# A change to a kernel

A Trainium2 kernel in Tile. Each change is traced through the code before it is run; then its result is given, and at the end why.

## The inputs

From the reference program:

~~~python
D_MODEL = 1024
BATCH = 1
SEQ = 1024
DEPTH = 2
DEC_BATCH = 8
DEC_SEQ = 1
PAST_LEN = 2048
PAGE_SIZE = 128
F32 = jnp.float32
EPS = 1e-6
N_EVEN = (DEPTH + 1) // 2
N_ODD = DEPTH // 2
GDN_HEADS = 4
GDN_DK = 128
GDN_DV = 128
GDN_CONV = 4
GDN_CHUNK = 64
GDN_QKV = GDN_HEADS * (2 * GDN_DK + GDN_DV)
SWA_GROUPS = ((128, 1), (512, 4), (2048, 16))
N_SWA_GROUPS = 3
SWA_HEADS = 4
SWA_HD = 128
SWA_GW = SWA_HEADS * SWA_HD
LRU_WIDTH = D_MODEL
LRU_BLOCKS = 4
LRU_BW = LRU_WIDTH // LRU_BLOCKS
LRU_CONV = 4
LRU_C = 8.0
MEM_LEN = 256
MEM_HEADS = 4
MEM_HD = 128
MEM_W = MEM_HEADS * MEM_HD
EVEN_SIZES = (GDN_QKV, GDN_HEADS * GDN_DV, GDN_HEADS, GDN_HEADS,
              3 * N_SWA_GROUPS * SWA_GW, SWA_GW, MEM_W, MEM_W)
EVEN_IN = sum(EVEN_SIZES)
EVEN_MIX = GDN_HEADS * GDN_DV + SWA_GW + MEM_W
ODD_SIZES = (LRU_WIDTH, LRU_WIDTH, MEM_W, MEM_W)
ODD_IN = sum(ODD_SIZES)
ODD_MIX = LRU_WIDTH + MEM_W
kernel_name = 'hybrid_gdn_dilated_rglru_mem_decoder_step'
~~~

The reference program's inputs, by name, type and shape:

~~~text
x_prompt: float32 [1, 1024, 1024]
x_sample: float32 [8, 1, 1024]
state_gdn: float32 [1, 8, 4, 128, 128]
state_gdn_conv: float32 [1, 8, 3, 1536]
cache_swa1: float32 [1, 8, 128, 2, 4, 128]
cache_swa2: float32 [1, 8, 512, 2, 4, 128]
cache_swa3: float32 [1, 8, 2048, 2, 4, 128]
state_lru: float32 [1, 8, 1024]
state_lru_conv: float32 [1, 8, 3, 1024]
cache_mem: float32 [2, 8, 256, 2, 4, 128]
mem_prompt: float32 [1, 256, 1024]
norm_pre: float32 [2, 1024]
norm_post: float32 [2, 1024]
mem_norm: float32 [2, 1024]
w_mem_kv: float32 [2, 1024, 1024]
w_in_even: float32 [1, 1024, 8200]
w_out_even: float32 [1, 1536, 1024]
gdn_conv_w: float32 [1, 4, 1536]
gdn_a_log: float32 [1, 4]
gdn_dt_bias: float32 [1, 4]
gdn_norm: float32 [1, 128]
w_in_odd: float32 [1, 1024, 3072]
w_out_odd: float32 [1, 1536, 1024]
lru_conv_w: float32 [1, 4, 1024]
lru_conv_b: float32 [1, 1024]
lru_wa: float32 [1, 4, 256, 256]
lru_ba: float32 [1, 4, 256]
lru_wx: float32 [1, 4, 256, 256]
lru_bx: float32 [1, 4, 256]
lru_lambda: float32 [1, 1024]
~~~

## The kernel

This version passes the check below. Parts that the changes do not touch are left out, as marked.

~~~python
from contextlib import ExitStack, nullcontext
import numpy as np
import concourse.bass as bass
from concourse import mybir
F32 = mybir.dt.float32
F32R = mybir.dt.float32r
I32 = mybir.dt.int32
AF = mybir.ActivationFunctionType
ALU = mybir.AluOpType
AX = mybir.AxisListType
PSUM = bass.MemoryType.PSUM
DRAM = bass.MemoryType.DRAM
P = 128
NT = 1032
CH = ((0, 352), (352, 336), (688, 344))
CW = 352
# ... lines 17 to 52 left out
def body(ctx, tc, I, O):
    nc = tc.nc
    V, S, G, T = nc.vector, nc.scalar, nc.gpsimd, nc.tensor
    cst = ctx.enter_context(tc.tile_pool(name="cst", bufs=1))
    wp = ctx.enter_context(tc.tile_pool(name="wp", bufs=3))
    dr = ctx.enter_context(tc.tile_pool(name="dr", bufs=1, space=DRAM))
# ... lines 59 to 64 left out
            banks[k] = es.enter_context(tc.tile_pool(name="ps" + k, bufs=v, space=PSUM, reuse_waits="tile"))
# ... lines 66 to 69 left out
    nc.scalar.dma_start(out=cs, in_=I["cst"])
    nc.scalar.dma_start(out=vec, in_=I["vecs"])
# ... lines 72 to 95 left out
    for g in range(3):
        n = (LEN[g] - 1) * 1024
        parts = (1, 2, 8)[g]
        for b in range(8):
            a = I[f"cache_swa{g + 1}"][0, b].rearrange("l c h d -> (l c h d)")[1024:]
# ... lines 101 to 127 left out
    def mm3(ps, w, x, pace=None, mid=()):
        last = len(w) - 1
        for k, ((wh, wl), (xh, xl)) in enumerate(zip(w, x)):
            if k in mid:
                tick()
            with tc.issue_after(pace.pop(0)) if pace else nullcontext():
                T.matmul(ps, wh, xh, start=k == 0, stop=False)
                T.matmul(ps, wh, xl, start=False, stop=False)
                T.matmul(ps, wl, xh, start=False, stop=k == last)
    def proj(aps, x, name, drain, chunks=(0, 1, 2), pace=None):
        w = load_w(aps, name)
        def run(chunks):
            for ci in chunks:
                c0 = CH[ci][0]
                n = x[ci][0][0].shape[1]
                ps = banks["p"].tile([P, 512], F32, name=f"{name}p{ci}", tag="pp")
                mm3(ps[:, :n], w, x[ci], pace)
                drain(ci, c0, n, ps[:, :n])
                tick()
        run(chunks)
        return lambda: run([c for c in (0, 1, 2) if c not in chunks])
    def at_once(steps):
        while True:
            try:
# ... lines 152 to 158 stand in the diff
        x, y, t = (pool.tile([P, nb], F32, name=f"{name}{i}", tag=f"tr{i}{nb}", bufs=2) for i in "xyt")
        for b in range(nb):
            o = min(b * P, n - P)
            for k, sq in enumerate(sqs):
                T.matmul(cols[:, b:b + 1], sq[:, o:o + P], ones[:, 0:1], start=k == 0, stop=k == len(sqs) - 1)
        V.tensor_scalar(x, cols[:, :nb], scale, EPS, op0=ALU.mult, op1=ALU.add)
        rsqrt(y, x, t)
        dg = pool.tile([P, CW], F32, name=f"{name}d", tag="dg", bufs=1)
# ... lines 167 to 177 stand in the diff
            S.activation(sq[:, :n], xc[k], AF.Square)
            if k % 2:
# ... lines 180 to 187 stand in the diff
            V.scalar_tensor_tensor(hf[:, :n], xc[k], vc(gname, gi * 8 + k), rs, ALU.mult, ALU.mult)
            hi, lo = outs[k]
            S.copy(hi, hf[:, :n])
            (V if k % 2 else G).tensor_tensor(lo, hf[:, :n], hi, ALU.subtract)
    lanes = {}
    pinned = (mybir.EngineType.PE, mybir.EngineType.DVE, mybir.EngineType.Activation,
              mybir.EngineType.Pool, mybir.EngineType.SP)
    def start(lane, gen, lag=0):
        lanes.setdefault(lane, []).append([gen, lag])
    def tick():
        for lane in list(lanes):
            if not lanes[lane]:
                continue
            j = lanes[lane][0]
            if j[1] > 0:
                j[1] -= 1
                continue
            last = {}
            for i in reversed(nc.cur_bb.bb.instructions):
                if i.engine in pinned and i.engine not in last:
                    last[i.engine] = i
                    if len(last) == len(pinned):
                        break
            with ExitStack() as after:
                for ins in last.values():
# ... lines 213 to 217 left out
    def drain_lanes(*names):
        while any(lanes.get(n) for n in names):
            tick()
    kts, vts = {}, {}
    x1d = dr.tile([P, 8, NT], F32, name="x1d")
    mixd = {l: dr.tile([P, 12, 1024], F32, name=f"mixd{l}") for l in range(2)}
# ... lines 224 to 228 left out
    def mem_split(l, k, src, hi, lo):
        g = vc("nmem", l * 8 + k)
        S.activation(hi, src, AF.Copy, scale=g)
        V.scalar_tensor_tensor(lo, src, g, hi, ALU.mult, ALU.subtract)
    def mem_norm(pool):
# ... lines 234 to 236 left out
        for i in range(2):
            c = 8 // 2
            nc.sync.dma_start(out=xm[:, i * c:i * c + c], in_=I["memT"][:, i * c:i * c + c])
        for k in range(8):
            mem_split(0, k, xm[:, k, :], mh[:, k, :], ml[:, k, :])
        rs = pool.tile([P, 256], F32, name="mrs0")
        V.tensor_copy(rs, at_once(chan_rstd(pool, [xm[:, k, :] for k in range(8)], 256, "mr")))
        nc.scalar.dma_start(out=rsd, in_=rs)
        return [[(mh[:, k, :], ml[:, k, :]) for k in range(8)]], rs
    def mem_scaled(pool):
        rs = pool.tile([P, 512], F32, name="mrs1", tag="mpt", bufs=2)
        nc.sync.dma_start(out=rs[:, :256], in_=rsd)
        for i in range(2):
            t = pool.tile([P, 4, 256], F32, name=f"mss{i}", tag="pm", bufs=2)
            nc.sync.dma_start(out=t, in_=I["memT"][:, i * 4:i * 4 + 4])
            G.tensor_tensor(t, t, rs[:, None, :256].broadcast_to([P, 4, 256]), ALU.mult)
# ... lines 253 to 263 left out
    def mem_kv(l, mem, pool, part=None):
        outs, rs = mem
        def put(dst, ps):
            if rs is None:
                S.copy(dst, ps)
            else:
                V.tensor_tensor(dst, ps, rs, ALU.mult)
# ... lines 271 to 274 left out
        for h in range(4 if part != 1 else 0):
            def dk(ci, c0, n, ps, h=h):
                put(kt[:, h, :], ps)
            proj([I["wmem"][l, h]], outs, f"mk{l}{h}", dk, chunks=(0,))
        if part != 1:
            nc.scalar.dma_start(out=O["memk"][l], in_=kt)
        for h in range(4 if part != 0 else 0):
# ... lines 282 to 284 left out
            proj([I["wmem"][l, 4 + h]], outs, f"mv{l}{h}", dv, chunks=(0,))
            nc.scalar.dma_start(out=O["memv"][l, :, h, :], in_=vf)
            def turn(h=h, vf=vf):
                pt = ptile(f"mvt{l}{h}")
                for b in range(2):
                    T.transpose(pt[:, b * P:(b + 1) * P], vf[:, b * P:(b + 1) * P], ident)
                V.tensor_copy(vt[:, :, h, :], pt[:, :256].rearrange("p (b d) -> p b d", b=2))
                return
                yield
            at_once(turn())
    def silu_drain(pool, dst, dst_s, name):
        def f(ci, c0, n, ps):
            th = pool.tile([P, CW], F32, name=f"{name}t{ci}", tag="th", bufs=2)
            S.activation(th[:, :n], ps, AF.Tanh, scale=0.5)
# ... lines 299 to 303 left out
    def mem_attend(pool, l, h, q, gate, mix, tags=("pm", "mpt")):
        kt, vt = kts[l], vts[l]
        nm = pool.tile([P, 8], F32, name=f"nm{l}{h}", tag="nm", bufs=2)
        lt = pool.tile([P, 8], F32, name=f"lt{l}{h}", tag="lt", bufs=2)
        for half in range(2):
            pr = pool.tile([P, 4, 256], F32, name=f"pm{l}{h}{half}", tag=tags[0], bufs=1 if l or tags[0] != "pm" else 2)
            for b2 in range(2):
                ps = ptile(f"ms{l}{h}{half}{b2}")
                b0 = half * 4 + b2 * 2
                for b in range(2):
                    T.matmul(ps[:, b * 256:(b + 1) * 256], q[:, (b0 + b) * P:(b0 + b + 1) * P],
                             kt[:, h, :], start=True, stop=True)
                V.tensor_reduce(nm[:, b0:b0 + 2], ps.rearrange("p (b k) -> p b k", b=2),
                                axis=AX.X, op=ALU.max, negate=True)
                V.tensor_scalar(nm[:, b0:b0 + 2], nm[:, b0:b0 + 2], SC, None, op0=ALU.mult)
                for b in range(2):
                    S.activation(pr[:, b2 * 2 + b, :], ps[:, b * 256:(b + 1) * 256], AF.Exp,
                                 bias=nm[:, b0 + b:b0 + b + 1], scale=SC,
                                 accum_out=lt[:, b0 + b:b0 + b + 1])
            hs = slice(half * 4, half * 4 + 4)
            V.reciprocal(lt[:, hs], lt[:, hs])
            for b in range(4):
                V.tensor_scalar(pr[:, b, :], pr[:, b, :], lt[:, half * 4 + b:half * 4 + b + 1],
                                0.5, op0=ALU.mult, op1=ALU.mult)
            yield 1
            sts = []
            for kb in range(2):
                pt = ptile(f"mt{l}{h}{half}{kb}")
                for b in range(4):
                    T.transpose(pt[:, b * P:(b + 1) * P], pr[:, b, kb * P:(kb + 1) * P], ident)
                st = pool.tile([P, 512], F32, name=f"mpt{l}{h}{half}{kb}", tag=tags[1], bufs=2)
                V.tensor_copy(st, pt)
                sts.append(st)
            yield 1
            po = ptile(f"mo{l}{h}{half}")
            for kb in range(2):
                T.matmul(po, vt[:, kb, h, :], sts[kb], start=kb == 0, stop=kb == 1)
            V.tensor_tensor(mix[:, half * 512:(half + 1) * 512], po,
                            gate[:, half * 512:(half + 1) * 512], ALU.mult)
    def cached(pool, rows, pieces, nrow, gate, mix, name, kvb=3, lag=1):
        rows()
        yield 1
# ... lines 346 to 352 left out
        yield 3
        sc = pool.tile([P, ng, nrow], F32, name=f"{name}sc", tag="csc", bufs=2)
        vts = []
        for g, (qb, _, vload) in enumerate(pieces):
# ... lines 357 to 359 left out
            yield 1
# ... lines 361 to 367 left out
        yield lag
        ps = ctile(f"{name}mx")
# ... lines 370 to 376 left out
        yield lag
        ps = ctile(f"{name}my")
        T.matmul(ps[:, 0:1], mq, ones[0:1, 0:1], start=True, stop=True)
        V.tensor_scalar(sm[:, 1:2], ps[:, 0:1], SC, None, op0=ALU.mult)
        S.activation(sc, sc, AF.Exp, bias=sm[:, 1:2], scale=SC, accum_out=sm[:, 2:3])
        yield 1
        op = pool.tile([P, ng, P], F32, name=f"{name}op", tag="cop", bufs=1)
        for g, vt in enumerate(vts):
            G.tensor_tensor(vt, vt, sc[:, g, :, None].broadcast_to([P, nrow, P]), ALU.mult)
            V.tensor_reduce(op[:, g], vt.rearrange("p r d -> p d r"), axis=AX.X, op=ALU.add)
            yield 1
        yield lag
# ... lines 389 to 396 left out
        ps = ctile(f"{name}t")
        T.transpose(ps[:nrows, :P], cols, ident)
        rows = pool.tile([nrows, P], F32, name=f"{name}r", tag=f"rows{nrows}", bufs=2)
        S.copy(rows, ps[:nrows, :P])
        nc.sync.dma_start(out=scr, in_=rows)
        return rows
    def bcast_rows(pool, scr, name, tag):
        qb = pool.tile([P, P], F32, name=name, tag=tag, bufs=3)
        nc.sync.dma_start(out=qb, in_=scr[:, None, :].broadcast_to([8, 16, P]))
        return qb
    qms = [cst.tile([P, 4, 8], F32, name=f"qms{l}") for l in range(2)]
    gms = [cst.tile([P, 4, 8], F32, name=f"gms{l}") for l in range(2)]
    mixs = [cst.tile([P, 12, 8], F32, name=f"mixs{l}") for l in range(2)]
    def mem_cached(pool, l, h):
        scr = dr.tile([8, P], F32, name=f"qmd{l}{h}")
        src = I["cache_mem"][l].rearrange("b (j r) c h d -> (b j) r c h d", r=16)
        def load(i, c):
            return lambda t: nc.scalar.dma_start(out=t, in_=src[:, i * 8:i * 8 + 8, c, h, :])
        def pieces():
# ... lines 416 to 422 stand in the diff
            S.copy(q[:, c0:c0 + npr], ps[:, :npr])
            if npr < n:
                S.copy(qms[l][:, h, :], ps[:, npr:n])
        return proj([wq], x, f"wq{l}{h}", dq, chunks)
    def mem_gate(pool, l, h, x, wg, tag="gm", bufs=1):
        gt = pool.tile([P, 1024], F32, name=f"gm{l}{h}", tag=tag, bufs=bufs)
        proj([wg], x, f"wg{l}{h}", silu_drain(pool, gt, gms[l][:, h, :], f"gm{l}{h}"))
        return gt
    def mem_branch(pool, l, h, gt, q):
        mix = pool.tile([P, 1024], F32, name=f"mm{l}{h}", tag="mm")
        at_once(mem_attend(pool, l, h, q, gt, mix))
        nc.scalar.dma_start(out=mixd[l][:, 8 + h, :], in_=mix)
        return mix
    ahead = {}
    def swa_qkv(h, g, c, x, t, pace=None):
        dil = DIL[g]
        def d(ci, c0, n, ps):
            npr = n - 8 if ci == 2 else n
# ... lines 441 to 448 left out
        proj([I["we"][16 + (c * 3 + g) * 4 + h]], x, f"ws{h}{g}{c}", d, pace=pace)
    def swa_gate(h, x, pool, gt):
        proj([I["we"][52 + h]], x, f"wb{h}", silu_drain(pool, gt, sgs[:, h, :], f"sg{h}"))
    def swa_ahead(pool, x, key, pace=None):
        name = "pa" + "".join(map(str, key))
        t = pool.tile([P, 1024], F32, name=name, tag=("qm", "gm", "mm")[len(ahead) % 3])
        if len(key) == 1:
            swa_gate(key[0], x, pool, t)
        else:
            swa_qkv(*key, x, t, pace)
        ahead[key] = dr.tile([P, 1024], F32, name=name + "d")
        nc.scalar.dma_start(out=ahead[key], in_=t)
# ... lines 461 to 464 left out
    def gate_weights(pool):
        wb = pool.tile([P, 8, 8], F32, name="wb")
        nc.scalar.dma_start(out=wb, in_=I["wba"])
        V.tensor_copy(wbh, wb)
        V.tensor_tensor(wbl, wb, wbh, ALU.subtract)
    def even_gdn(x, prep, sprep):
        with ExitStack() as es:
            gp = pool(es, "gp")
            me = pool(es, "me")
            def mem_head(h):
                q = me.tile([P, 1024], F32, name=f"qm0{h}", tag="qm")
                mem_query(0, h, x, I["we"][56 + h], q)
                mem_branch(me, 0, h, mem_gate(me, 0, h, x, I["we"][60 + h]), q)
# ... lines 478 to 482 left out
            nc.scalar.dma_start(out=cst_s[:, 0:3], in_=I["gcs"])
# ... lines 484 to 490 left out
            for ci, (c0, n) in enumerate(CH):
                ps = banks["p"].tile([P, 512], F32, name=f"bap{ci}", tag="pp")
                mm3(ps[0:8, :n], [(wbh[:, k, :], wbl[:, k, :]) for k in range(8)], x[ci])
# ... lines 494 to 502 left out
            S.activation(sm3(0), bac[:, 0:4, :], AF.Tanh, scale=0.5)
# ... lines 504 to 506 left out
            S.activation(sm(2), sm(2), AF.Exp, scale=-1.0)
# ... lines 508 to 543 left out
            def conv_tile(ti, name, tag, t1=t1, bufs=2):
# ... lines 545 to 548 left out
                proj([I["we"][ti]], x, f"wg{ti}", d)
                G.tensor_copy(gpre[:, ti, :], pre[:, 1027:1035])
                G.tensor_copy(gcp[:, ti, :], pre[:, 1024:1027])
                acc = t1.tile([P, 1024], F32, name=f"acc{ti}", tag="acc", bufs=1)
                S.activation(acc, pre[:, 0:1024], AF.Copy, scale=vc("gconv", ti * 4))
                for j in range(1, 4):
                    V.scalar_tensor_tensor(acc, pre[:, j:j + 1024], vc("gconv", ti * 4 + j), acc,
                                           ALU.mult, ALU.add)
                out = t1.tile([P, 1024], F32, name=name, tag=tag, bufs=bufs)
                S.activation(out, acc, AF.Tanh, scale=0.5)
                V.scalar_tensor_tensor(out, out, 1.0, acc, ALU.add, ALU.mult)
# ... lines 560 to 577 left out
            def values(h):
                vr = conv_tile(8 + h, f"vr{h}", "vr", bufs=1)
                vtok = t1.tile([P, 1024], F32, name=f"vtok{h}", tag="ktok", bufs=2)
                for half in range(2):
                    ps = ptile(f"vt{h}{half}")
                    for b in range(4):
                        bb = half * 4 + b
                        T.transpose(ps[:, b * P:(b + 1) * P], vr[:, bb * P:(bb + 1) * P], ident)
                        S.activation(vtok[:, bb * P:(bb + 1) * P], ps[:, b * P:(b + 1) * P], AF.Copy,
                                     scale=sm3(HBETA)[:, h, bb:bb + 1])
# ... lines 588 to 645 left out
            def inverse():
# ... lines 647 to 653 left out
                yield 5
                for i in range(1, 32):
# ... lines 656 to 659 left out
                    if i in (9, 14, 18, 21, 24, 26, 28, 30):
                        yield 1
# ... lines 662 to 667 left out
            def sample():
# ... lines 669 to 678 left out
                S.activation(sc2, sc, AF.Tanh, scale=0.5)
                V.scalar_tensor_tensor(sc, sc2, 1.0, sc, ALU.add, ALU.mult)
                V.tensor_tensor(sc2, sc, sc, ALU.mult)
                yield 1
# ... lines 683 to 693 left out
                for b in range(8):
                    t = t3p.tile([P, 4, P], F32, name=f"gst{b}")
                    nc.scalar.dma_start(out=t, in_=I["state_gdn"][0, b].rearrange("h k v -> k h v"))
                    sts.append(t)
                yield 2
# ... lines 699 to 718 left out
                yield 2
# ... lines 720 to 735 left out
                for b in range(8):
                    yield 1
# ... lines 738 to 742 left out
                    for h in range(4):
                        S.activation(st[:, h, :], st[:, h, :], AF.Copy, scale=brow[:, 1, h, b:b + 1])
# ... lines 745 to 747 left out
                yield 1
# ... lines 749 to 754 left out
            q0 = me.tile([P, 1024], F32, name="qm00", tag="qm")
            mem_query(0, 0, x, I["we"][56], q0)
            g0 = mem_gate(me, 0, 0, x, I["we"][60])
            def attend0():
                mix = me.tile([P, 1024], F32, name="mm00", tag="mm")
                yield from mem_attend(me, 0, 0, q0, g0, mix)
                nc.scalar.dma_start(out=mixd[0][:, 8, :], in_=mix)
            start("attend", attend0())
            for key in ((0,), (0, 1, 0), (0, 0, 0),):
                swa_ahead(t3p, x, key)
            drain_lanes("sample", "attend", "inverse")
            mem_scaled(me)
# ... lines 767 to 772 left out
            def chain(h):
# ... lines 774 to 830 left out
                for b in range(8):
# ... lines 832 to 843 left out
                    if Sx is not None:
                        T.matmul(ps[:, 256:384], aqt[2][:, b], Sx, start=True, stop=True)
                        S.activation(ot[:, b], ps[:, 256:384], AF.Copy, scale=sm3(EGC)[:, h, b:b + 1])
# ... lines 847 to 859 left out
            def gate(h):
                z = zp.tile([P, 1024], F32, name=f"gz{h}", tag="gz", bufs=1)
                zs = zp.tile([P, 8], F32, name=f"gzs{h}", tag="gzs", bufs=1)
                proj([I["we"][12 + h]], x, f"wz{h}", silu_drain(zp, z, zs, f"gz{h}"))
                return z, zs
            def finish(h, ot, z, zs):
                for half in range(2):
                    ps = ptile(f"gf{h}{half}")
                    for b in range(4):
                        bb = half * 4 + b
                        V.tensor_scalar(ot[:, bb], ot[:, bb], sm3(OS)[:, h, bb:bb + 1], None, op0=ALU.mult)
                        T.transpose(ps[:, b * P:(b + 1) * P], ot[:, bb], ident)
                    hs = slice(half * 512, half * 512 + 512)
                    V.scalar_tensor_tensor(z[:, hs], ps, gnh, z[:, hs], ALU.mult, ALU.mult)
                V.scalar_tensor_tensor(mixs[0][:, h, :], os_[:, h], gnh, zs, ALU.mult, ALU.mult)
                nc.scalar.dma_start(out=mixd[0][:, h, :], in_=z)
            prev = None
            for h in range(4):
                with tc.high_priority(offset=HP):
# ... lines 879 to 889 stand in the diff
                swa_ahead(me, x, key, pace)
            finish(*prev)
    def even_swa(x, sh0, sxa, order):
        with ExitStack() as es:
            ca = pool(es, "ca")
            sp = pool(es, "sp")
            def then(lane, gen):
                start(lane, gen)
                return
                yield
            def group(h, g, raw, ml, nums):
                q, k, v = raw
                vt = sp.tile([P, 8, P], F32, name=f"svt{h}{g}", tag="svt", bufs=1)
                for half in range(2):
                    ps = ptile(f"svp{h}{g}{half}")
                    for b in range(4):
                        bb = half * 4 + b
                        T.transpose(ps[:, b * P:(b + 1) * P], v[:, bb * P:(bb + 1) * P], ident)
                    V.tensor_copy(vt[:, half * 4:half * 4 + 4], ps.rearrange("p (b d) -> p b d", b=4))
                pr = sp.tile([P, 8, 256], F32, name=f"spr{h}{g}", tag="spr", bufs=1)
                nm = sp.tile([P, 8], F32, name=f"snm{h}{g}", tag="snm", bufs=2)
                prevs = [g == 0 and bb > 0 or g == 1 and bb % 2 == 1 for bb in range(8)]
                for b2 in range(4):
                    if b2 % 2 == 0:
                        yield 1
                    ps = ptile(f"ss{h}{g}{b2}")
                    for b in range(2):
# ... lines 917 to 922 left out
                        V.tensor_tensor_reduce(pr[:, bb, :w], po, mask, 1.0, NEG, ALU.add, ALU.max,
# ... lines 924 to 926 left out
                    for b in range(2):
                        bb = b2 * 2 + b
                        w = 256 if prevs[bb] else P
                        S.activation(pr[:, bb, :w], pr[:, bb, :w], AF.Exp, bias=nm[:, bb:bb + 1], scale=SC,
                                     accum_out=ml[:, 1, g, bb:bb + 1])
                yield 1
                num = sp.tile([P, 1024], F32, name=f"snum{h}{g}", tag="snum", bufs=3)
                nums.append(num)
                for half in range(2):
                    parts = []
                    for b2 in (half * 2, half * 2 + 1):
# ... lines 938 to 940 left out
                        for bb in (b2 * 2, b2 * 2 + 1):
                            nn = 2 if prevs[bb] else 1
                            for j in range(nn):
                                T.transpose(tr[:, w:w + P], pr[:, bb, j * P:(j + 1) * P], ident)
                                cols.append((bb, bb - (nn - 1 - j), w, j == 0, j == nn - 1))
                                w += P
                        pt = sp.tile([P, 512], F32, name=f"spt{h}{g}{b2}", tag="spt", bufs=2)
                        S.copy(pt[:, :w], tr[:, :w])
                        parts.append((pt, cols))
                    yield 1
                    po = ptile(f"so{h}{g}{half}")
                    for pt, cols in parts:
                        for bb, kb, o, st, sp_ in cols:
                            T.matmul(po[:, (bb % 4) * P:(bb % 4 + 1) * P], vt[:, kb, :], pt[:, o:o + P],
                                     start=st, stop=sp_)
                    S.copy(num[:, half * 512:(half + 1) * 512], po)
            def combine(h, ml, nums, done, gt=None):
                ps = ptile(f"slt{h}")
                T.transpose(ps[0:48, :P], ml.rearrange("p i g b -> p (i g b)"), ident)
                rows = sp.tile([48, P], F32, name=f"srow{h}", tag="srow", bufs=1)
# ... lines 961 to 963 left out
                yield 1
                al = sp.tile([8, 2, 3, P], F32, name=f"al{h}", tag="al", bufs=1)
# ... lines 966 to 973 left out
                yield 2
                nat = {g: lambda t, g=g: t.rearrange("b (r n) -> b n r", r=DIL[g]) for g in (1, 2)}
                w2 = {g: lambda t, g=g: t.rearrange("b (n r) -> b n r", r=DIL[g]) for g in (1, 2)}
                mm = sp.tile([8, 2, P], F32, name=f"smm{h}", tag="smm", bufs=1)
                f = sp.tile([8, 3, P], F32, name=f"sf{h}", tag="sf", bufs=1)
# ... lines 979 to 983 left out
                S.activation(f, f, AF.Exp, scale=SC)
# ... lines 985 to 992 left out
                yield 1
                fbs = []
                if gt is None:
                    gt = sp.tile([P, 1024], F32, name=f"sg{h}", tag="sg")
                    nc.sync.dma_start(out=gt, in_=ahead[h,])
                for g in range(3):
                    if g == 2:
                        yield 1
                    fb = sp.tile([P, 1024], F32, name=f"sfb{h}{g}", tag="sfb", bufs=2)
                    nc.sync.dma_start(out=fb, in_=fd[g][None, :].broadcast_to([P, 1024]))
                    fbs.append(fb)
                    if g == 1:
                        yield 2
# ... lines 1006 to 1016 left out
            def put(h, acc):
                nc.scalar.dma_start(out=mixd[0][:, 4 + h, :], in_=acc)
            last = {}
            for h in range(4):
                ml = sp.tile([P, 2, 3, 8], F32, name=f"sml{h}", tag="sml", bufs=2)
                nums = []
                for g in range(3):
                    raw = []
                    for c in range(3):
                        t = sp.tile([P, 1024], F32, name=f"sw{h}{g}{c}", tag="qkv", bufs=5)
                        if (h, g, c) in ahead:
                            nc.sync.dma_start(out=t, in_=ahead[h, g, c])
                            tick()
                        else:
                            swa_qkv(h, g, c, x, t)
                        raw.append(t)
                    for c, t in ((0, raw[1]), (1, raw[2])):
                        if g == 0:
                            nc.sync.dma_start(out=O["sw1p"][h, c], in_=t[:, 896:1024])
                        elif g == 1:
                            nc.sync.dma_start(out=O["sw2p"][h, c],
                                              in_=t[:, :1024].rearrange("p (r n) -> p r n", r=4)[:, :, 128:256])
                        else:
                            nc.sync.dma_start(out=O["sw3p"][h, c], in_=t[:, :1024])
                    start("group", group(h, g, raw, ml, nums))
                    if g == 2:
                        done = (lambda acc, h=h: put(h, acc)) if h < 3 else (lambda acc: last.update(acc=acc))
                        if h == 3:
# ... lines 1045 to 1051 stand in the diff
            qm = sp.tile([P, 1024], F32, name="qm03", tag="qkv", bufs=5)
            mem_query(0, 3, x, I["we"][59], qm)
# ... lines 1054 to 1068 stand in the diff
    def swa_cached(pool, l, h):
        scr = dr.tile([3, 3, 8, P], F32, name=f"sqd{h}")
        def rows():
            r = token_rows(pool, sqkv[:, h].rearrange("p c g b -> p (c g b)"), 72,
                           scr.rearrange("c g b d -> (c g b) d"), f"sr{h}")
            for g in range(3):
                for c in range(2):
                    r0 = ((c + 1) * 3 + g) * 8
                    nc.scalar.dma_start(out=O[f"sw{g + 1}s"][:, LEN[g] - 1, c, h, :], in_=r[r0:r0 + 8, :])
        def pieces():
            res = []
            for g in range(3):
                src = I[f"cache_swa{g + 1}"][0].rearrange("b (j r s) c h d -> (b j) r s c h d", r=8, s=DIL[g])
                def load(c, g=g, src=src):
                    def f(t):
                        nc.scalar.dma_start(out=t[:, 0:8, :], in_=src[:, :, 0, c, h, :])
                        G.memset(t[:, 8, :], 0.0)
                        nc.scalar.dma_start(out=t[0:P:16, 8, :], in_=scr[1 + c, g])
                    return f
                qb = bcast_rows(pool, scr[0, g], f"sqb{h}{g}", "cqb")
                res.append((qb, load(0), load(1)))
            return res
        return cached(pool, rows, pieces, 9, sgs[:, h, :], mixs[0][:, 4 + h, :], f"sc{h}", lag=2 if h == 3 else 1)
    def odd(x, sh1, eo, sxa, order):
        with ExitStack() as es:
            lp = pool(es, "lp")
            ca = pool(es, "ca1")
            qs, gs = {}, {}
            def query(h, chunks=(0, 1, 2)):
                qs[h] = eo.tile([P, 1024], F32, name=f"qm1{h}", tag="qm")
                return mem_query(1, h, x, I["wo"][16 + h], qs[h], chunks)
            def attend(h):
                at_once(mem_attend(lp, 1, h, qs[h], gs[h], gs[h]))
                nc.scalar.dma_start(out=mixd[1][:, 8 + h, :], in_=gs[h])
# ... lines 1103 to 1108 left out
            S.activation(e8, n8, AF.Exp, scale=-1.0)
# ... lines 1110 to 1124 left out
            nc.scalar.dma_start(out=cs4[:, 0:3], in_=I["lcs"])
            h0 = lp.tile([P, 8, 8], F32, name="lh0")
            nc.scalar.dma_start(out=h0, in_=I["lru0"])
# ... lines 1128 to 1132 left out
            def conv_in(n, m, chunks=(0, 1, 2)):
# ... lines 1134 to 1138 left out
                return pre, proj([I["wo"][ti]], x, f"wx{ti}", d, chunks)
            def conv(n, m, begun=None):
# ... lines 1141 to 1145 left out
                acc = lp.tile([P, NT], F32, name=f"lacc{ti}", tag="acc", bufs=2)
                V.tensor_scalar(acc[:, :1024], pre[:, 0:1024], vc("lconv", ti * 4), vc("lconvb", ti),
                                op0=ALU.mult, op1=ALU.add)
                for j in range(1, 4):
                    V.scalar_tensor_tensor(acc[:, :1024], pre[:, j:j + 1024], vc("lconv", ti * 4 + j),
                                           acc[:, :1024], ALU.mult, ALU.add)
                V.tensor_scalar(acc[:, 1024:], cs4[:, 0, ti], vc("lconv", ti * 4), vc("lconvb", ti),
                                op0=ALU.mult, op1=ALU.add)
                for j in range(1, 4):
                    V.scalar_tensor_tensor(acc[:, 1024:], cs4[:, j, ti], vc("lconv", ti * 4 + j),
                                           acc[:, 1024:], ALU.mult, ALU.add)
                hi = lp.tile([P, NT], F32R, name=f"lxh{ti}", tag="lxh", bufs=2)
                lo = lp.tile([P, NT], F32R, name=f"lxl{ti}", tag="lxl", bufs=2)
                S.copy(hi, acc)
                G.tensor_tensor(lo, acc, hi, ALU.subtract)
                xcs[n].append((acc, hi, lo))
            def gate(n, m):
                ti = n * 2 + m
                gt = lp.tile([P, NT], F32, name=f"lgt{ti}", tag="lgt", bufs=2)
                proj([I["wo"][8 + ti]], x, f"wgo{ti}", silu_drain(lp, gt, gt[:, 1024:], f"lgt{ti}"))
                gts[n].append(gt)
            def recur(n, m, wl):
                ti = n * 2 + m
                xs = [[(hi[:, c0:c0 + nn], lo[:, c0:c0 + nn]) for _, hi, lo in xcs[n]] for c0, nn in CH]
                acc = xcs[n][m][0]
                tr = lp.tile([P, NT], F32, name=f"ltr{ti}", tag="tr", bufs=2)
                tx = lp.tile([P, NT], F32, name=f"ltx{ti}", tag="tx", bufs=1)
                for w, dst in ((0, tr), (1, tx)):
                    ww = [wl[w * 4 + k * 2 + m] for k in range(2)]
                    for ci, (c0, nn) in enumerate(CH):
                        ps = banks["p"].tile([P, 512], F32, name=f"lg{ti}{w}{ci}", tag="pp")
                        mm3(ps[:, :nn], ww, xs[ci])
                        S.activation(dst[:, c0:c0 + nn], ps[:, :nn], AF.Tanh, scale=0.5,
# ... lines 1179 to 1181 left out
                V.scalar_tensor_tensor(tx, tx, 1.0, acc, ALU.add, ALU.mult)
                a = lp.tile([P, NT], F32, name=f"la{ti}", tag="la", bufs=1)
                S.activation(a, tr, AF.Exp, scale=-1.0)
                S.activation(tr, tr, AF.Tanh, scale=0.5)
# ... lines 1186 to 1188 left out
                hh = acc
# ... lines 1190 to 1196 left out
                G.tensor_copy(mixs[1][:, ti, :], gt[:, 1024:])
                nc.scalar.dma_start(out=mixd[1][:, ti, :], in_=gt[:, :1024])
            wl = None
            for n in range(4):
# ... lines 1201 to 1214 left out
                if n < 3:
                    gate(n, 0)
                    gs[n] = mem_gate(lp, 1, n, x, I["wo"][20 + n])
                    attend(n)
                    gate(n, 1)
                    wl = load_w([I["wlru"][n]], f"wl{n}")
                    recur(n, 0, wl)
                    start("cached", mem_cached(ca, 1, n))
                else:
                    gs[n] = mem_gate(lp, 1, n, x, I["wo"][20 + n])
                    wl = load_w([I["wlru"][n]], f"wl{n}")
                    attend(3)
# ... lines 1227 to 1229 left out
                    drain_lanes("cached")
                    sh1.close()
                    xa = mix_tiles(1, sxa)
                    w0 = out_weights(1, 0, "a")
                    for k in range(6):
                        mix_load(1, xa, k)
                    for k in (8, 9, 10):
                        mix_load(1, xa, k)
                    mix_put(xa, 11, gs[3])
                    mix_put(xa, 6, gts[3][0])
                    mix_put(xa, 7, gts[3][1])
# ... lines 1241 to 1244 left out
        return xa, w0
    CA = CH[0][1] + CH[1][1]
    CB = CH[2][1]
    def mix_tiles(l, stack):
        pl = pool(stack, f"mxa{l}", "right")
        return {k: (pl.tile([P, CA], F32R, name=f"mah{l}{k}"), pl.tile([P, CA], F32R, name=f"mal{l}{k}"))
                for k in range(12)}
    def mix_put(xa, k, src):
        hi, lo = xa[k]
        S.copy(hi, src[:, :CA])
        V.tensor_tensor(lo, src[:, :CA], hi, ALU.subtract)
    def mix_load(l, xa, k):
        mf = wp.tile([P, NT], F32, name=f"mf{l}{k}", tag="w")
        nc.sync.dma_start(out=mf[:, :CA], in_=mixd[l][:, k, :CA])
        mix_put(xa, k, mf)
    def out_weights(l, m, tag):
        return load_w([I["wout"][l, m, 0], I["wout"][l, m, 1]], f"wo{l}{m}{tag}", V)
    def out_layer(l, xa, xa_stack, order, late, w0):
        with ExitStack() as so:
# ... lines 1264 to 1266 left out
            ca = pool(sc, f"cz{l}")
            xb = {}
            xs = [[tuple(t[:, c0:c0 + n] for t in xa[k]) for k in order] for c0, n in CH[:2]]
            y = {}
            if l == 0:
                split_banks(p=4, a=1, c=3)
            def drain(ci, m, ps, n):
                if m == 0:
                    y[ci] = (yp.tile([P, 8, CW], F32, name=f"y{l}{ci}", tag="y", bufs=3),
                             yp.tile([P, CW], F32, name=f"ya{l}{ci}", tag="ya", bufs=2))
                t, acc = y[ci]
                S.copy(t[:, m, :n], ps)
                if m == 0:
                    S.activation(acc[:, :n], ps, AF.Square)
                else:
                    sq = yp.tile([P, CW], F32, name=f"ysq{l}{ci}{m}", tag="ysq", bufs=2 if l else 1)
                    S.activation(sq[:, :n], ps, AF.Square)
                    V.tensor_tensor(acc[:, :n], acc[:, :n], sq[:, :n], ALU.add)
            def one(m, cis, xx, tag, w=None):
                w = w or out_weights(l, m, tag)
                w = [w[k] for k in order]
# ... lines 1288 to 1294 stand in the diff
                mf = wp.tile([P, NT], F32, name=f"mg{l}{k}", tag="w")
                nc.sync.dma_start(out=mf[:, :CB - 8], in_=mixd[l][:, k, CA:])
                G.tensor_copy(mf[:, CB - 8:CB], mixs[l][:, k, :])
                hi, lo = (pb.tile([P, CB], F32R, name=f"mb{i}{l}{k}", tag=f"mb{i}{len(xb)}") for i in "hl")
                S.copy(hi, mf[:, :CB])
                V.tensor_tensor(lo, mf[:, :CB], hi, ALU.subtract)
                xb[k] = (hi[:, :], lo[:, :])
            for f in late:
                start("cached", f(ca))
            for m in range(8):
                one(m, (0, 1), xs, "a", None if m else w0)
                if m == 7:
                    drain_lanes("cached")
                if 2 <= m < 8:
                    for k in order[2 * (m - 2):2 * (m - 2) + 2]:
                        tail(k)
            xa_stack.close()
            sc.close()
            nst = ExitStack()
            h1 = new_h(pool(nst, "h1", "right"), 1, (0, 1)) if l == 0 else None
            eo = pool(nst, "eo", "right") if l == 0 else None
            sx = ExitStack()
            xp = pool(sx, f"xr{l}", "right")
            np_ = pool(so, f"np{l}")
            def residual(ci):
                c0, n = CH[ci]
                res = []
                for i in range(0, 8, 2):
                    t = xp.tile([P, 2, CW], F32, name=f"xr{l}{ci}{i}", tag="xr", bufs=12 if l else 4)
                    nc.sync.dma_start(out=t[:, :, :n], in_=(I["xT"] if l == 0 else x1d)[:, i:i + 2, c0:c0 + n])
                    res += [t[:, j, :n] for j in range(2)]
                return res
            def chain(ci, xr):
                c0, n = CH[ci]
                t, acc = y[ci]
                yk = [t[:, k, :n] for k in range(8)]
                rs = yield from tok_rstd(np_, [acc], n, 1.0 / 1024.0, f"po{l}{ci}", ptile if l else ctile)
                for k in range(8):
                    V.scalar_tensor_tensor(yk[k], yk[k], vc("npost", l * 8 + k), rs, ALU.mult, ALU.mult)
# ... lines 1334 to 1340 stand in the diff
                    norm_split(np_, yk, n, "npre", 1, rs, h1[ci], f"hn{ci}", 2)
                else:
                    for i in range(0, 8, 2):
                        nc.sync.dma_start(out=O["yT"][:, i:i + 2, c0:c0 + n], in_=t[:, i:i + 2, :n])
            xr = {}
            for m in range(8):
                if m in (0, 1):
                    xr[m] = residual(m)
                    start(f"norm{m}", chain(m, xr[m]))
                if m == 5:
                    xr[2] = residual(2)
                one(m, (2,), {2: [xb[k] for k in order]}, "b")
            drain_lanes("norm0", "norm1")
            if l == 0:
                start("norm2", chain(2, xr[2]))
                tick()
                mem_kv(1, mem_reload(pb), np_)
                drain_lanes("norm2")
            else:
# ... lines 1360 to 1367 left out
    with ExitStack() as st:
        n0 = pool(st, "n0")
        mk0 = mem_norm(n0)
        def x_rstd(ci):
            c0, n = CH[ci]
            xc = n0.tile([P, 8, CW], F32, name=f"x0{ci}", tag="xc", bufs=3)
            for i in (0, 4):
                with ExitStack() as after:
                    if ci == 2:
                        after.enter_context(tc.issue_after(w_loads[5]))
                    nc.sync.dma_start(out=xc[:, i:i + 4, :n], in_=I["xT"][:, i:i + 4, c0:c0 + n])
            xk = [xc[:, k, :n] for k in range(8)]
            return xk, at_once(chan_rstd(n0, xk, n, f"r0{ci}"))
        def x_norm(ci, xk, rs):
            norm_split(n0, xk, CH[ci][1], "npre", 0, rs, h0[ci], f"n0{ci}", 4)
        r0 = x_rstd(0)
        mem_kv(0, mk0, n0, 0)
        x_norm(0, *r0)
        r1 = x_rstd(1)
        mem_kv(0, mk0, n0, 1)
        r2 = x_rstd(2)
        x_norm(1, *r1)
        x_norm(2, *r2)
        gate_weights(n0)
# ... lines 1392 to 1402 stand in the diff
    split_banks(p=4, a=3, c=1)
    bulk_on[0] = True
    order = [0, 1, 2, 3, 4, 5, 8, 9, 10, 11, 6, 7]
    xa, w0 = odd(h1, sh1, eo, sxa, order)
    assert not bulk
    bulk_on[0] = False
    late = [lambda ca, h=h: mem_cached(ca, 1, h) for h in (3,)]
    out_layer(1, xa, sxa, order, late, w0)
_OUTS = {
    "yT": (P, 8, NT), "gdn_p": (4, P, P), "gdn_s": (8, 4, P, P), "gcp": (P, 12, 3), "gcs": (P, 3, 12, 8),
    "sw1p": (4, 2, P, P), "sw2p": (4, 2, P, 4, P), "sw3p": (4, 2, P, 1024),
    "sw1s": (8, 128, 2, 4, P), "sw2s": (8, 512, 2, 4, P), "sw3s": (8, 2048, 2, 4, P),
    "lru_p": (P, 8), "lru_s": (P, 8, 8), "lcp": (P, 8, 3), "lcs": (P, 3, 8, 8),
    "memk": (2, P, 4, 256), "memv": (2, P, 4, 256),
}
def _pack(x):
    a = {k: np.asarray(v) for k, v in x.items()}
    def chan(t):
# ... lines 1421 to 1443 left out
    we = tiles(a["w_in_even"][0], cols, 8)[:, 0]
# ... lines 1445 to 1447 left out
    xx = np.concatenate([a["x_prompt"][0], a["x_sample"][:, 0]], 0)
    d = {
        "cst": _consts(), "vecs": vec, "xT": chan(xx), "memT": chan(a["mem_prompt"][0]),
        "wmem": np.stack([tiles(a["w_mem_kv"][l], np.arange(1024), 8)[:, 0] for l in range(2)]),
        "we": we, "wba": wba, "wout": wout,
# ... lines 1453 to 1482 left out
def kernel(**inputs):
    import concourse.bacc as bacc
    import concourse.tile as tile
    from concourse.bass_utils import run_bass_kernel_spmd
    arrays = _pack(inputs)
    nc = bacc.Bacc("TRN2", target_bir_lowering=False, num_devices=1)
    I = {n: nc.dram_tensor(n, v.shape, mybir.dt.from_np(v.dtype), kind="ExternalInput").ap()
         for n, v in arrays.items()}
    O = {n: nc.dram_tensor("o_" + n, s, F32, kind="ExternalOutput").ap() for n, s in _OUTS.items()}
    with tile.TileContext(nc, schedule_with_timeline_sim=True) as tc, ExitStack() as ctx:
        body(ctx, tc, I, O)
    r = run_bass_kernel_spmd(nc, [arrays], core_ids=[0])
    return _unpack({n: r.results[0]["o_" + n] for n in _OUTS})
~~~

## The check

Each version is built for the chip and then run in the instruction-level simulator with its race detector on. The run must end, and the outputs must be finite and agree with the reference within bounds. A version can fail by a data race, a semaphore race, a deadlock, NaN or inf, wrong values, a read of memory that it has not written, or a refusal by the build. The simulator fills memory that was never written with NaN and refuses most reads of bytes that still belong to an earlier tile. Tile gives a tile its slot at its first write; tiles of one tag take their slots in the order in which the code first writes them, while other ready work may be reordered; a deadlock over slots is found when the kernel is built. The race detector takes semaphore waits and drains, with what follows from them, as order. Queue order serves between TensorE's matmuls and transposes, except in the row-tile case below; on another engine it does not order a compute instruction's write after an earlier compute instruction's read, whatever the distance. It also counts as data races, when nothing orders them, two engines on one PSUM bank and 32-partition quadrant, reads included; two matmuls from different row tiles of one tiling mode into one bank and quadrant; and two Pool instructions in which different Q7 cores both read or both write the same 16 partitions, the cores being counted from each operand's start partition. A wait on an engine's compute instruction covers its earlier compute instructions. Most reads of SBUF or PSUM bytes last written under another tensor's name are refused, padding included.

## Change 1, to the kernel above

~~~diff
--- before.py
+++ after.py
@@ -152,7 +152,7 @@
                 next(steps)
             except StopIteration as e:
                 return e.value
-    def tok_rstd(pool, sqs, n, scale, name, pt=None):
+    def tok_rstd(pool, sqs, n, scale, name, pt=None, lag=1):
         nb = -(-n // P)
         pt = pt or ctile
         cols = pt(f"{name}c")
@@ -167,11 +167,11 @@
         for b in range(nb):
             o, w = b * P, min(P, n - b * P)
             V.tensor_scalar(dg[:, o:o + w], ident[:, P - w:], y[:, b:b + 1], None, op0=ALU.mult)
-        yield 1
+        yield lag
         bc = pt(f"{name}b")
         T.matmul(bc[:, :n], ones, dg[:, :n], start=True, stop=True)
         return bc[:, :n]
-    def chan_rstd(pool, xc, n, name):
+    def chan_rstd(pool, xc, n, name, lags=(1, 1)):
         sqs = []
         for k in range(8):
             sq = pool.tile([P, CW], F32, name=f"{name}sq{k}", tag=f"sq{k % 2}", bufs=1 if k % 2 else 4)
@@ -180,8 +180,8 @@
                 V.tensor_tensor(sqs[-1][:, :n], sqs[-1][:, :n], sq[:, :n], ALU.add)
             else:
                 sqs.append(sq)
-        yield 1
-        return (yield from tok_rstd(pool, sqs, n, 1.0 / 1024.0, name))
+        yield lags[0]
+        return (yield from tok_rstd(pool, sqs, n, 1.0 / 1024.0, name, lag=lags[1]))
     def norm_split(pool, xc, n, gname, gi, rs, outs, name, hb=2):
         for k in range(8):
             hf = pool.tile([P, CW], F32, name=f"{name}hf{k}", tag="hf", bufs=hb)
@@ -416,7 +416,7 @@
             qb = bcast_rows(pool, scr, f"mqb{l}{h}", "cqb")
             return [(qb, load(i, 0), load(i, 1)) for i in range(2)]
         return cached(pool, lambda: token_rows(pool, qms[l][:, h, :], 8, scr, f"mq{l}{h}"), pieces, 8,
-                      gms[l][:, h, :], mixs[l][:, 8 + h, :], f"mc{l}{h}", 3 - l, 2 if h == 3 else 1 + 2 * l)
+                      gms[l][:, h, :], mixs[l][:, 8 + h, :], f"mc{l}{h}", 3 - l, 2 if h == 3 or h == 2 and l == 0 else 1 + 2 * l)
     def mem_query(l, h, x, wq, q, chunks=(0, 1, 2)):
         def dq(ci, c0, n, ps):
             npr = min(n, 1024 - c0)
@@ -879,11 +879,10 @@
                     ot = chain(h)
                 if prev:
                     finish(*prev)
-                if h < 2:
-                    mem_head(h + 1)
-                else:
-                    for key in ((), (), ((1,), (2,), (1, 0, 0)), ((0, 0, 1), (0, 0, 2), (1, 0, 1)))[h]:
-                        swa_ahead(me, x, key)
+                if h == 0:
+                    mem_head(1)
+                for key in ((), ((1, 1, 0), (1, 1, 1)), ((1,), (2,), (1, 0, 0)), ((0, 0, 1), (0, 0, 2), (1, 0, 1)))[h]:
+                    swa_ahead(me, x, key)
                 prev = (h, ot) + gate(h)
             pace = [i for i in steps for _ in range(2)]
             for key in ((0, 1, 1),):
@@ -1045,7 +1044,7 @@
                             gt = sp.tile([P, 1024], F32, name="sg3", tag="sg")
                         job = combine(h, ml, nums, done, gt if h == 3 else None)
                         lanes["group"].append([then("combine", job), 0])
-                for f, i in (((mem_cached, 0), (mem_cached, 1)), ((mem_cached, 2), (swa_cached, 0)),
+                for f, i in (((mem_cached, 0), (mem_cached, 1)), ((swa_cached, 0),),
                              ((swa_cached, 1), (swa_cached, 2)), ())[h]:
                     start("cached", f(ca, 0, i))
             gm = mem_gate(sp, 0, 3, x, I["we"][63], "qkv", 5)
@@ -1054,15 +1053,26 @@
             drain_lanes("group")
             start("attend", mem_attend(sp, 0, 3, qm, gm, gm, tags=("spr", "spt")))
             swa_gate(3, x, sp, gt)
+            gm2 = mem_gate(sp, 0, 2, x, I["we"][62], "qkv", 5)
+            qm2 = sp.tile([P, 1024], F32, name="qm02", tag="qkv", bufs=5)
+            mem_query(0, 2, x, I["we"][58], qm2)
+            def attend2():
+                yield from mem_attend(sp, 0, 2, qm2, gm2, gm2, tags=("spr", "spt"))
+                nc.scalar.dma_start(out=mixd[0][:, 10, :], in_=gm2)
+            start("attend", attend2())
             sh0.close()
             xa = mix_tiles(0, sxa)
             drain_lanes("cached")
             w0 = out_weights(0, 0, "a")
-            for k in order[:-2]:
+            for k in order[:-3]:
                 mix_load(0, xa, k)
                 tick()
-            drain_lanes("attend", "combine")
-            for k, t in ((11, gm), (7, last["acc"])):
+            drain_lanes("attend")
+            for k, t in ((11, gm), (10, gm2)):
+                mix_put(xa, k, t)
+            nc.scalar.dma_start(out=mixd[0][:, 11, CA:], in_=gm[:, CA:])
+            drain_lanes("combine")
+            for k, t in ((7, last["acc"]),):
                 mix_put(xa, k, t)
                 nc.scalar.dma_start(out=mixd[0][:, k, CA:], in_=t[:, CA:])
             return xa, w0
@@ -1288,7 +1298,7 @@
                 for ci in cis:
                     n = CH[ci][1]
                     ps = banks["p"].tile([P, 512], F32, name=f"wo{l}{m}p{ci}", tag="pp")
-                    mm3(ps[:, :n], w, xx[ci], mid=(6,) if tag == "a" else ())
+                    mm3(ps[:, :n], w, xx[ci], mid=(((4, 8) if l == 0 else (6,)) if tag == "a" else ()))
                     drain(ci, m, ps[:, :n], n)
                     tick()
             def tail(k):
@@ -1334,7 +1344,7 @@
                     (V if k % 2 else G).tensor_tensor(yk[k], yk[k], xr[k], ALU.add)
                 if l == 0:
                     nc.scalar.dma_start(out=x1d[:, :, c0:c0 + n], in_=t[:, :, :n])
-                    rs = yield from chan_rstd(np_, yk, n, f"pr{ci}")
+                    rs = yield from chan_rstd(np_, yk, n, f"pr{ci}", ((2, 1), (2, 1), (4, 2))[ci])
                     if ci == 2:
                         sx.close()
                         h1.extend(new_h(pool(nst, "h1c", "right"), 1, (2,)))
@@ -1392,11 +1402,11 @@
     split_banks(p=3, a=3, c=2)
     bulk_on[0] = True
     even_gdn(h0, prep, sprep)
-    order = [0, 1, 2, 3, 8, 9, 10, 4, 5, 6, 11, 7]
+    order = [0, 1, 2, 3, 8, 9, 4, 5, 6, 11, 10, 7]
     sxa = ExitStack()
     split_banks(p=4, a=3, c=1)
     xa, w0 = even_swa(h0, sh0, sxa, order)
-    late = [lambda ca: swa_cached(ca, 0, 3), lambda ca: mem_cached(ca, 0, 3)]
+    late = [lambda ca: swa_cached(ca, 0, 3), lambda ca: mem_cached(ca, 0, 2), lambda ca: mem_cached(ca, 0, 3)]
     bulk_on[0] = False
     h1, sh1, eo = out_layer(0, xa, sxa, order, late, w0)
     sxa = ExitStack()
~~~

### Trace

1. The hunks in order.
   - `tok_rstd` and `chan_rstd` gain `lag` and `lags`, which only replace `yield 1` counts.
   - `mem_cached`: lag for l=0, h=2 becomes 2.
   - `even_gdn`: head 2 of memory attention leaves; keys (1,1,0) and (1,1,1) join `ahead` at h=1, tags qm/gm/mm.
   - `even_swa`: `(mem_cached, 2)` leaves the "cached" lane.
   - `even_swa` tail: `gm2` and `qm2` on tag "qkv" (bufs=5), `attend2` with tags spr/spt, `order[:-3]`, `mix_put` for 11, 10 and 7, and DMAs to `mixd[0]`.
   - `one`: `mid` is (4, 8) for l=0, tag "a".
   - `chain`: lags for `chan_rstd`.
   - Main: `order` becomes `[0,1,2,3,8,9,4,5,6,11,10,7]`; `late` gains `mem_cached(ca, 0, 2)` between its two jobs.

2. Lags in the rstd helpers. `at_once` discards the yielded numbers, so direct callers are unchanged. In `chain`, "norm0" and "norm1" are drained, and "norm2" is drained after `mem_kv`. `ctile` serves them when l=0. A longer lag moves instructions but keeps the `sqs`, `dg`, `bc` chain in one generator. No operand changes.

3. Keys (1,1,0) and (1,1,1). `swa_ahead` picks the tag with `len(ahead) % 3`. Before h=0 of the chain loop, `ahead` holds (0,), (0,1,0) and (0,0,0), so its length is 3. At h=1 the new keys take "qm" and "gm", and at h=2 (1,) takes "mm", (2,) "qm", (1,0,0) "gm". Each three-index key stores to its own DRAM tile before `even_swa` loads it through `if (h, g, c) in ahead`. The sample columns come from the same `swa_qkv` drain. Writer precedes reader.

4. Does `qms[0][:, 2, :]` have a writer before its reader? `mem_query(0, 2, ...)` writes it through `S.copy(qms[l][:, h, :], ps[:, npr:n])` at chunk 2: c0=688, n=344, npr=336, leaving 8 columns. `mem_gate(sp, 0, 2, ...)` hands `gms[l][:, h, :]` to `silu_drain`. Both are traced in `even_swa`, before `out_layer` starts the late job. Moving `(mem_cached, 2)` out of the earlier lane was therefore consistent, and this place closes.

5. The "qkv" slots: do five buffers hold the late tiles? After `drain_lanes("group")` the raw q, k, v tiles have no pending readers. `gm`, `qm`, `gm2`, `qm2` are four tiles, live together at most. The two attend generators sit in one lane: the second `spr` tile waits only for readers already written by the first generator. No cycle follows from these lines.

6. Prompt columns of mix 10 and 11. `attend2` sends all 1024 columns of `gm2` to `mixd[0][:, 10, :]`. `drain_lanes("attend")` finishes both generators before `mix_put(xa, 11, gm)` and `mix_put(xa, 10, gm2)`. Columns CA=688 onward of 11 go out from `gm`, and those of 7 from `last["acc"]`. The remaining nine, `order[:-3]` = 0,1,2,3,8,9,4,5,6, are loaded from `mixd`, and none was moved to a later producer. All twelve `xa` pairs are filled.

7. Sample columns. `tail(k)` does `G.tensor_copy(mf[:, CB - 8:CB], mixs[l][:, k, :])`. The late jobs supply `mixs[0]` index 7 (swa h=3), 10 (mem h=2) and 11 (mem h=3). Which tails run before `drain_lanes("cached")` at m=7? The slice is `order[2 * (m - 2):2 * (m - 2) + 2]`.
   - m=2: 0, 1. m=3: 2, 3. m=4: 8, 9. m=5: 4, 5.
   - m=6: indices 8 and 9 are 6 and 11.
   - m=7: 10, 7, after the drain.

   The old order gave 5, 6 at m=6 and 11, 7 at m=7. So index 11 is now read one round earlier, without the drain, although its job is last in the lane.

8. Has `mem_cached(ca, 0, 3)` finished by m=6? Ticks in `one` per chunk: k=4, k=8 and one after `drain`, so 3; two chunks give 6 per m. The first trip m=0 ends at tick 6, m=3 at 24, m=6 at 42, and its tails follow. The lane steps only `lanes[lane][0]`, so the jobs run one after another.

9. Minimum length of each job, from printed yields, with `yield v` costing v ticks:
   - swa h=3, three pieces, lag 2: 1+3+3+2+2+1+3+2 = 17, so 18 ticks.
   - mem h=2, two pieces, lag now 2: 1+3+2+2+2+1+2+2 = 15, so 16 ticks.
   - mem h=3, lag 2: likewise 16.

   The jobs occupy ticks 1–18, 19–34 and 35–50. Left-out lines inside `cached` can only add yields. At tick 42 the last job has spent 7 of its 15: it is still in its score steps.

10. Could mix 11 be written earlier within that job? The last piece's `V.tensor_reduce(op[:, g], ...)` comes after 1+3+2+2+2+1+1 = 12 ticks of yields, at tick 47, and the mix output depends on `op`. That is later than 42. The body of `load_w` is left out; the printed calls place ticks in `mm3`, `proj` and `one`, and one extra tick per weight load would still give 42+7 = 49 in total only if such ticks existed. Nothing printed shows any.

11. Consequence. `tail(11)` is traced when no instruction has written `mixs[0][:, 11, :]`. The printed writers of that tile in layer 0 are `finish` for 0–3 and the cached jobs; the only job for 11 is the unfinished one. Tile orders accesses by trace order, so the later write waits behind this read instead of feeding it. The GpSimd copy takes eight columns of never-written SBUF, NaN in the simulator, which would then pass into `hi`, `lo` and the sample-token matmul. No race arises, because the later write is a tracked write-after-read.

12. `mem_cached(0, 2)` feeds 10, which is read after the drain, and 7 likewise. The denser `mid` ticks fall between matmuls of one accumulation group, but the lane work uses other PSUM tiles, and two live tiles never share a bank.

13. Weighing: the certain fault on the printed counts is the read of `mixs[0][:, 11, :]` at m=6, with 42 ticks available against 47 to 50 needed. It does not depend on the schedule, since trace order itself is wrong. The forecast is a read of memory not yet written; NaN downstream is its consequence. The remaining doubt is hidden ticks in the weight load.

Verdict before the run: it reads memory that it has not written, or goes out of bounds (chance of passing: 9 in 100).

### Result

The version read memory that it had not written, or went out of bounds.

~~~text
RuntimeError: Attempt to read data for sbuf tensor mixs0_85 (id: 12) accessed memory that's uninitialized
~~~

## Trying a fix

Steps 7 to 11 found it: `mixs0_85` is the tile named `mixs0`, and `tail(11)` reads its index 11 in round 6 before the job has written it. The drain must precede the round 6 tails; placing it there rests on no tick count.

~~~diff
--- before.py
+++ after.py
@@ -1314,5 +1314,5 @@
             for m in range(8):
                 one(m, (0, 1), xs, "a", None if m else w0)
-                if m == 7:
+                if m == 6:
                     drain_lanes("cached")
                 if 2 <= m < 8:
~~~

All three late jobs now end before `tail(6)` and `tail(11)` are traced, so indices 11, 10 and 7 of `mixs[0]` have writers. By the printed counts about eight ticks move from round 7 to the end of round 6. Layer 1 has one late job, likely finished by then. The change's longer-lived memory tiles in `even_swa` could still hide a second fault in space or slots, but nothing printed points to one. Chance of passing: 86 in 100.

The patched version passed the check.

The pass confirms that draining before the round 6 tails removes the read; it was not run on a chip. The patch cures the fault, because every late job is traced to its end first. By the printed counts the last eight ticks are now traced before the round 6 tails instead of in round 7. That the drain "must precede" these tails is too strict: swapping 10 and 11 in `order` would put the read of 11 behind the old drain and read 10 in round 6, after its job's end at tick 34, but that would rest on tick counts.

## Why change 1 failed

The check's rule decides: a GpSimd copy may not read SBUF that was never written, and Tile does not make a read wait for a write traced after it. Before the change, 11 and 7 stood last in `order`, so `drain_lanes("cached")` at m=7 came before both reads. The message names the tile and not the index. The job for 6 was already drained in `even_swa`, so of the two round 6 reads that the patch moves behind the drain, only that of 11 lacked its writer. By the code a chip would be harmed as well: stale bytes would enter the eight sample columns (not run).

The trace in hindsight. Steps 7 to 11 decided it. The 42 ticks, the jobs ending at ticks 18, 34 and 50, and the reduce at tick 47 all recount from the printed calls and yields.

Step 10 is false in "42+7 = 49": `None if m else w0` hands m=0 its weights, so only m=1 to 6 load any by that tail, giving 48. That is still short of 50.

Step 9's "`yield v` costing v ticks" rested on the left-out end of `tick`, and step 10 on the body of `load_w`. The result settles that such lines did not finish the job in time, and the patched version needs no such count. Step 11's NaN travelling on was not reached, as the simulator stopped at the read.

To carry over. When a change reorders a consumption list or queues another job in a lane stepped by ticks, check for each entry whether its read is traced before or after the drain, and whether its writer's job is finished by then.
